# Two-layer model: recurrent mixing, attention, convolutional gated feed-forward, RMS norms

A Trainium2 kernel in Tile, and a series of changes to it. Each change is traced through the code, then its result is given.

The kernel keeps the hidden state transposed, as `KD` = 8 blocks of 128 features by `T` = 512 tokens, and runs `layer0`, `ffn`, `attention`, `ffn` and a final norm. `Weights` streams each packed matrix through the two-slot `stg` stage and splits every unit into an F32R `hi`/`lo` pair from the three-slot pool `wsp`; `mm3` then forms three products per block into one PSUM bank. `norm_add` scales the blocks and gathers their squares, `rms_cols` sums the squares over features by matmul, and `rms_rows` spreads the result over partitions. ScalarE, VectorE and GPSIMD share the elementwise work, and Python generators interleave independent chains of instructions. Tile slots and the dependencies tracked per tile order the engines and the DMAs.

## The inputs

The reference program's inputs, by name, type and shape:

~~~text
x: float32 [1, 512, 1024]
positions: int32 [1, 512]
norm_mix: float32 [2, 1024]
norm_ffn: float32 [2, 1024]
norm_final: float32 [1024]
mix_w_in: float32 [1, 1024, 2560]
mix_w_out: float32 [1, 1024, 1024]
s5_A_re: float32 [1, 32, 64]
s5_A_im: float32 [1, 32, 64]
s5_log_dt: float32 [1, 32]
s5_B_re: float32 [1, 32, 64, 16]
s5_B_im: float32 [1, 32, 64, 16]
s5_C_re: float32 [1, 32, 16, 64]
s5_C_im: float32 [1, 32, 16, 64]
s5_D: float32 [1, 32, 16]
s5_glu_w: float32 [1, 512, 512]
s5_glu_b: float32 [1, 512]
hgrn_gamma: float32 [2, 512]
hgrn_norm: float32 [1, 512]
att_w_qkv: float32 [1, 1024, 4608]
att_w_o: float32 [1, 512, 1024]
ffn_w_in: float32 [2, 1024, 5632]
ffn_conv_w: float32 [2, 3, 5632]
ffn_conv_b: float32 [2, 5632]
ffn_w_out: float32 [2, 2816, 1024]
~~~

## The kernel

This version passes the check below. Parts that the changes do not touch are left out, as marked.

~~~python
import math
from contextlib import ExitStack
import numpy as np
import concourse.bass as bass
import concourse.tile as tile
from concourse import mybir
F32 = mybir.dt.float32
F32R = mybir.dt.float32r
I32 = mybir.dt.int32
AF = mybir.ActivationFunctionType
OP = mybir.AluOpType
D = 1024
T = 512
KD = 8
FF = 2816
NF = FF // 128
EPS = 1e-6
PI = math.pi
INV2PI = 1.0 / (2.0 * PI)
MAGIC = 12582912.0
C1 = 6.28125
C2 = 2.0 * PI - C1
TURN_HI = float(np.float32(INV2PI))
TURN_LO = INV2PI - TURN_HI
TWOPI = 6.283185
NEG = -1e30
BF = mybir.dt.bfloat16
LN2A = 0.693359375
LN2B = math.log(2.0) - LN2A
def _const():
    c = {}
    k = np.arange(128)
    c["meanw"] = np.full((128, 1), 1.0 / D)
    c["sgn"] = np.where(k < 64, -1.0, 1.0)[:, None]
    c["jv"] = np.repeat(np.arange(9.0)[None], 128, 0)
# ... lines 36 to 40 left out
    for l in range(5):
        B = 1 << l
# ... lines 43 to 47 left out
    i = k[:, None]
    c["mask"] = np.where(np.concatenate([k[None] >= i, k[None] <= i, (k[None] <= i) & ((i - k[None]) % 4 == 0)], 1), 0.0, NEG)
    c["freq"] = np.repeat((np.float32(500000.0) ** (-np.arange(8, dtype=np.float32) * 2.0 / 16))[None], 128, 0)
    mask = np.ascontiguousarray(c.pop("mask").astype(np.float32))
    off, cols, n = {}, [], 0
    for name, a in c.items():
        off[name] = (n, n + a.shape[1])
        n += a.shape[1]
        cols.append(a)
    return mask, off, np.ascontiguousarray(np.concatenate(cols, 1).astype(np.float32))
MASK, COFF, CONST = _const()
NC1 = COFF["ident"][1]
class Weights:
    def __init__(self, k, ap, unit, first=0):
        self.k, self.ap, self.unit = k, ap, unit
        self.n = ap.shape[1] // unit
        self.per = max(1, 2048 // unit)
        self.at = 0
        self.stage, self.left, self.i = None, 0, 0
        self.first = first
    def load(self):
        k, u = self.k, self.unit
        n = 1 if self.at < self.first else min(self.per, self.n - self.at)
        self.stage, self.left, self.i = k.wst.tile([128, 2048], F32, name="stg"), n, 0
        k.nc.sync.dma_start(self.stage[:, :n * u], self.ap[:, self.at * u:(self.at + n) * u])
    def next(self):
        k, nc, u = self.k, self.k.nc, self.unit
        if self.left == 0:
            self.load()
        s = self.stage[:, self.i * u:(self.i + 1) * u]
        self.i, self.left = self.i + 1, self.left - 1
        hi = k.wsp.tile([128, 1024], F32R, name="whi")
        lo = k.wsp.tile([128, 1024], F32R, name="wlo")
        nc.scalar.activation(hi[:, :u], s, AF.Copy)
        nc.vector.tensor_tensor(lo[:, :u], s, hi[:, :u].bitcast(F32), op=OP.subtract)
        self.at += 1
        return hi, lo
class Chains:
    def __init__(self):
        self.live = []
    def add(self, chain):
        self.live.append(chain)
    def step(self):
        for c in list(self.live):
            if next(c, self) is self:
                self.live.remove(c)
    def drain(self):
        while self.live:
            self.step()
class Kernel:
    def __init__(self, tc, a, out, dbg=None, stop=None):
        self.tc, self.nc, self.a, self.out = tc, tc.nc, a, out
        self.dbg = dbg or (lambda *x: None)
        self.stop = stop
    def run(self):
        tc, nc = self.tc, self.nc
        with ExitStack() as ctx:
            P = lambda name, bufs=1, **kw: ctx.enter_context(tc.tile_pool(name=name, bufs=bufs, **kw))
            self.cp = P("cp")
            self.wst = P("wst", 2)
            self.wsp = P("wsp", 3)
            self.xp = P("xp")
            self.acc = P("acc", 4, space=bass.MemoryType.PSUM)
            self.aux = P("aux", 4, space=bass.MemoryType.PSUM)
            self.cst = self.cp.tile([128, CONST.shape[1]], F32, name="cst")
            for name, (u, v) in COFF.items():
                setattr(self, name, self.cst[:, u:v])
            self.gn = self.cp.tile([128, 5, KD], F32, name="gn")
            nc.sync.dma_start(self.gn, self.a["gn"])
            self.s5a = self.cp.tile([128, 3, 32], F32, name="s5a")
            nc.scalar.dma_start(self.s5a, self.a["s5a"])
            nc.scalar.dma_start(self.cst[:, :NC1], self.a["cst"][:, :NC1])
            self.ones = self.cp.tile([128, 128], F32, name="ones")
            nc.vector.memset(self.ones, 1.0)
            self.big = P("big")
            self.layer0()
            self.ffn(0, 2)
            self.dbg("h1", self.h)
            self.attention()
            self.dbg("h2", self.h)
            self.ffn(1, 4)
            self.final()
    def mm3(self, pt, sh, sl, mh, ml, first, last):
        mm = self.nc.tensor.matmul
        mm(pt, sh, mh, start=first, stop=False)
        mm(pt, sl, mh, start=False, stop=False)
        mm(pt, sh, ml, start=False, stop=last)
    def split(self, hi, lo, x, hi_out=None, lo_out=None):
        nc = self.nc
        nc.scalar.activation(hi, x, AF.Copy)
        nc.vector.tensor_tensor(lo, x, hi.bitcast(F32), op=OP.subtract)
    def accbank(self):
        return self.acc.tile([128, T], F32, name="pt")
    def auxbank(self):
        return self.aux.tile([128, T], F32, name="px")
    def rsqrt(self, y, x, pool, n):
        V = self.nc.vector
        t = pool.tile([128, n], F32, name="rqt")
        i = pool.tile([128, n], I32, name="rqi")
        V.tensor_scalar(i, x.bitcast(I32), -0.5, 1597463007.0, op0=OP.mult, op1=OP.add)
        g = i.bitcast(F32)
        for s in range(3):
            V.scalar_tensor_tensor(t, g, -0.5, g, op0=OP.mult, op1=OP.mult)
            V.tensor_tensor(t, t, x, op=OP.mult)
            V.scalar_tensor_tensor(y, t, 1.5, g, op0=OP.add, op1=OP.mult)
            g = y
    def norm(self, gi, split=True):
        self.ngi, self.nsplit = gi, split
        if split:
            self.xh = self.xp.tile([128, KD, T], F32R, name="xh")
            self.xl = self.xp.tile([128, KD, T], F32R, name="xl")
        else:
            self.hg = self.xp.tile([128, KD, T], F32, name="xh")
        self.ss = [self.xp.tile([128, T], F32, name=f"ss{i}") for i in range(2)]
    def norm_add(self, i, x, first=False):
        nc = self.nc
        g = self.gn[:, self.ngi, i:i + 1]
        if self.nsplit:
            nc.scalar.activation(self.xh[:, i], x, AF.Copy, scale=g)
            nc.vector.scalar_tensor_tensor(self.xl[:, i], x, g, self.xh[:, i].bitcast(F32), op0=OP.mult, op1=OP.subtract)
        ss = self.ss[i % 2]
        sq = ss if i < 2 else self.xp.tile([128, T], F32, name=f"sq{i % 2}")
        if i % 2 or first:
            nc.scalar.activation(sq, x, AF.Square)
        else:
            nc.gpsimd.tensor_tensor(sq, x, x, op=OP.mult)
        if i > 1:
            (nc.vector if i % 2 or first else nc.gpsimd).tensor_tensor(ss, ss, sq, op=OP.add)
        if not self.nsplit:
            nc.scalar.activation(self.hg[:, i], x, AF.Copy, scale=g)
    def rms_cols(self, classes=False):
        nc, ss = self.nc, self.ss
        n = 8 if classes else 4
        pn = self.auxbank()
        for b in range(n):
            for i in range(2):
                x = ss[i][:, 128 * b:128 * b + 128] if b < 4 else ss[i].rearrange("p (i r) -> p r i", r=4)[:, b - 4]
                nc.tensor.matmul(pn[:, b:b + 1], x, self.meanw, start=(i == 0), stop=(i == 1))
        rc = self.xp.tile([128, 8], F32, name="rc")
        ms = self.xp.tile([128, 8], F32, name="ms")
        nc.vector.tensor_scalar(ms[:, :n], pn[:, :n], EPS, None, op0=OP.add)
        self.rsqrt(rc[:, :n], ms[:, :n], self.xp, n)
        return rc
    def rms_rows(self, rc, copy=True):
        nc = self.nc
        pb = self.auxbank()
        for b in range(4):
            nc.tensor.transpose(pb[:, 128 * b:128 * b + 128], rc[:, b:b + 1].to_broadcast([128, 128]), self.ident)
        if not copy:
            return pb
        rs = self.xp.tile([128, T], F32, name="rs")
        nc.scalar.activation(rs, pb, AF.Copy)
        return rs
    def proj(self, w):
        xh, xl = self.xh, self.xl
        hi, lo = w.next()
        pt = self.accbank()
        for q in range(KD):
            b = slice(128 * q, 128 * q + 128)
            self.mm3(pt, hi[:, b], lo[:, b], xh[:, q], xl[:, q], q == 0, q == KD - 1)
        return pt
    def turns(self, r, x, tmp):
        V = self.nc.vector
        V.tensor_scalar(tmp, x, INV2PI, MAGIC, op0=OP.mult, op1=OP.add)
        V.tensor_scalar(tmp, tmp, -MAGIC, None, op0=OP.add)
        V.scalar_tensor_tensor(r, tmp, -C1, x, op0=OP.mult, op1=OP.add)
        V.scalar_tensor_tensor(r, tmp, -C2, r, op0=OP.mult, op1=OP.add)
        V.tensor_scalar(tmp, r, TURN_HI, None, op0=OP.mult)
        V.scalar_tensor_tensor(r, r, TURN_LO, tmp, op0=OP.mult, op1=OP.add)
        V.tensor_scalar(r, r, 0.5, -0.5, op0=OP.min, op1=OP.max)
    def frac(self, eng, x, tmp):
        eng.tensor_scalar(tmp, x, MAGIC, -MAGIC, op0=OP.add, op1=OP.add)
        eng.tensor_tensor(x, x, tmp, op=OP.subtract)
    def sincos(self, s, c, r, scale=TWOPI):
        A = self.nc.scalar
        A.activation(s, r, AF.Sin, scale=scale)
        A.activation(c, r, AF.Sin, scale=0.5 * TWOPI)
        A.activation(c, c, AF.Square)
        A.activation(c, c, AF.Copy, scale=-2.0, bias=1.0)
    def exp(self, out, x, pool, n):
        V = self.nc.vector
        t = lambda name, d=F32: pool.tile([128, n], d, name=name)
# ... lines 230 to 241 left out
    def layer0(self):
        tc, nc, a = self.tc, self.nc, self.a
        with ExitStack() as ctx:
            P = lambda name, bufs=1, **kw: ctx.enter_context(tc.tile_pool(name=name, bufs=bufs, **kw))
            self.w1, self.nb = P("w10"), 5
            self.wk = wk = P("wk0", 2)
            self.dr = P("dr0", 2, space=bass.MemoryType.DRAM)
            x = self.big.tile([128, KD, T], F32, name="H")
            w = Weights(self, a["w_mix"], 1024, 4)
            for i in range(KD):
                (nc.scalar if i % 2 else nc.sync).dma_start(x[:, i], a["xT"][:, i])
                if i == 0:
                    w.load()
            nc.scalar.dma_start(self.cst[:, NC1:], a["cst"][:, NC1:])
            self.norm(0)
            pu = [self.accbank() for _ in range(4)]
            for kk in range(4):
                hi, lo = w.next()
                for k in ((2 * kk, 2 * kk + 1) if kk < 2 else ()):
                    self.norm_add(k, x[:, k], True)
                for j, m in ([(j, m) for j in range(2) for m in range(4)] if kk < 3 else [(j, m) for m in range(4) for j in range(2)]):
                    q, o = 2 * kk + j, 128 * (2 * m + j)
                    self.mm3(pu[m], hi[:, o:o + 128], lo[:, o:o + 128], self.xh[:, q], self.xl[:, q], q == 0, q == KD - 1)
                if kk == 1:
                    for k in range(4, KD):
                        self.norm_add(k, x[:, k], True)
                if kk == 2:
                    self.rc = self.rms_cols()
                    self.rs = rs = self.rms_rows(self.rc)
            self.u = self.w1.tile([128, 4, T], F32, name="u")
            self.gate = [self.w1.tile([128, T], F32, name=f"gg{h}") for h in range(4)]
            self.v = self.w1.tile([128, 4, T], F32, name="v")
            ch = Chains()
            def gate(h):
                gg = self.gate[h]
                nc.vector.tensor_tensor(gg, self.proj(w), rs, op=OP.mult)
                nc.scalar.activation(gg, gg, AF.Silu)
            with tc.tile_pool(name="s50", bufs=2) as self.s5p, tc.tile_pool(name="s51", bufs=1) as self.s51:
                self.U, st = [], {}
                self.s5_small()
                for ft in range(4):
                    self.s5_in(ft, pu[ft], rs)
                gate(0)
                st[0] = self.s5_setup(0)
# ... lines 286 to 297 left out
            with tc.tile_pool(name="mo", bufs=1) as mo:
                self.mh = mo.tile([128, KD, T], F32R, name="mh")
                self.ml = mo.tile([128, KD, T], F32R, name="ml")
                with tc.tile_pool(name="hg0", bufs=2) as self.hgp, tc.tile_pool(name="hg1", bufs=1) as self.hg1:
# ... lines 302 to 310 left out
                    self.h = h = self.big.tile([128, KD, T], F32, name="H")
# ... lines 312 to 318 left out
    def tmp(self):
        return self.wk.tile([128, T], F32, name="b", bufs=self.nb)
    def hgrn_small(self):
        nc, w1 = self.nc, self.hg1
        V = nc.vector
        t = lambda name, *s: w1.tile([128, *s], F32, name=name)
# ... lines 325 to 355 left out
    def hgrn_head(self, h, pf, pq, rs):
        nc, wk = self.nc, self.hgp
        V, PL, mm = nc.vector, nc.gpsimd, nc.tensor.matmul
        t = lambda name, *s: wk.tile([128, *s], F32, name=name)
# ... lines 360 to 381 left out
        for l in range(9):
            B = 1 << l
# ... lines 384 to 450 left out
    def hgrn_inner(self, h, s1, m):
        nc = self.nc
        V = nc.vector
        V.tensor_tensor(m, s1, self.hmask[:, None, :].to_broadcast([128, 4, 112]), op=OP.mult)
        for l in range(5):
            B = 1 << l
            d = m[:, :, 80:112].rearrange("p c (n two b) -> p c n two b", two=2, b=B)[:, :, :, 1]
            V.tensor_tensor(d, d, m[:, :, 16 * l:16 * l + 16].rearrange("p c (n b) -> p c n b", b=B), op=OP.add)
        for s in range(4):
            r = slice(32 * s, 32 * s + 32)
            nc.gpsimd.tensor_copy(self.attd[h % 2][r, :, r], m[r, :, 80:112])
    def glu(self):
        nc = self.nc
        z = self.big.tile([128, KD, T], F32R, name="H")
        for i in range(4):
            self.split(z[:, i], z[:, 4 + i], self.u[:, i])
        gb = self.w1.tile([128, 4], F32, name="glub")
        nc.scalar.dma_start(gb, self.a["glub"])
        w = Weights(self, self.a["w_glu"], 512)
        for m in range(4):
# ... lines 471 to 481 left out
            yield
    def mix_out(self, w, k0, first):
        nc = self.nc
        for m in range(KD):
# ... lines 486 to 497 left out
    def s5_small(self):
        nc, a, w1 = self.nc, self.a, self.s51
        G = 32
        sp = self.s5a
        z = lambda name, *s: [w1.tile([128, *s], F32, name=f"{name}{i}") for i in range(2)]
        self.bb = w1.tile([128, 8, 48], F32, name="bb")
# ... lines 504 to 508 left out
        self.s5D = w1.tile([128, 4], F32, name="s5D")
        nc.scalar.dma_start(self.s5D, a["s5D"])
        are, aim, ldt = sp[:, 0], sp[:, 1], sp[:, 2]
        t = lambda name, *s: w1.tile([128, *s], F32, name=name)
        dt, la, ph, tmp = t("dt", G), t("la", G), t("ph", G), t("tmp", G)
        V = nc.vector
# ... lines 515 to 555 left out
    def s5_in(self, ft, pt, rs):
        nc = self.nc
        ui = self.u[:, ft].rearrange("p (j m) -> p m j", j=8)
        nc.vector.tensor_tensor(ui, pt.rearrange("p (m j) -> p m j", j=8),
                                rs.rearrange("p (m j) -> p m j", j=8), op=OP.mult)
        d = self.dr.tile([8, 128, 64], F32, name="ud")
        nc.scalar.dma_start(d.rearrange("j p m -> p j m"), self.u[:, ft].rearrange("p (j m) -> p j m", j=8))
        U = self.s51.tile([128, 8, 64], F32, name=f"U{ft}")
        nc.scalar.dma_start(U, d.rearrange("j (c g) m -> (j c) g m", g=8))
        self.U.append(U)
    def s5_setup(self, ft):
        nc, a, wk, w1 = self.nc, self.a, self.s5p, self.s51
        gs = slice(8 * ft, 8 * ft + 8)
        V, PL = nc.vector, nc.gpsimd
        t = lambda name, *s, p=wk: p.tile([128, *s], F32, name=name)
        B = lambda ap, s: ap.to_broadcast([128, *s])
# ... lines 572 to 598 left out
        ca, c_t = self.ca[ft % 2], w1.tile([128, 8, 9, 16], F32, name="g2")
# ... lines 600 to 623 left out
    def s5_chain(self, i, tables):
        if i:
            yield
        yield from self.s5_data(i, tables)
        yield
        tables = self.s5_setup(i + 2)
        yield
        yield from self.s5_data(i + 2, tables)
    def s5_data(self, ft, tables):
        nc = self.nc
        V, PL = nc.vector, nc.gpsimd
        gt, ca, tz, cs, sn, dec = tables
        U = self.U[ft]
# ... lines 637 to 650 left out
        X = self.tmp().rearrange("p (g m) -> p g m", g=8)
# ... lines 652 to 664 left out
        d = self.dr.tile([8, 128, 64], F32, name="yd")
        nc.scalar.dma_start(d.rearrange("i (c g) m -> (i c) (g m)", g=8), ys)
        yb = self.tmp()
        nc.scalar.dma_start(yb.rearrange("p (i m) -> p i m", i=8), d.rearrange("i p m -> p i m"))
        yield
        V.scalar_tensor_tensor(yb, self.u[:, ft], self.s5D[:, ft:ft + 1], yb, op0=OP.mult, op1=OP.add)
        nc.scalar.activation(self.u[:, ft], yb, AF.Gelu_apprx_tanh)
    def ffn(self, layer, gi):
        tc, nc, a, h = self.tc, self.nc, self.a, self.h
        V = nc.vector
        with tc.tile_pool(name="wkf", bufs=2) as self.wk, tc.tile_pool(name="ff1", bufs=1) as p1:
            self.nb = 5
            cw = p1.tile([128, 2 * NF, 4], F32, name="cw")
            nc.scalar.dma_start(cw, a["conv"][:, layer])
            ah = p1.tile([128, NF, T], F32R, name="ah")
            al = p1.tile([128, NF, T], F32R, name="al")
            hus = [p1.tile([128, T + 2], F32, name=f"hu{i}") for i in range(4)]
            for x in hus:
                nc.gpsimd.memset(x[:, 0:2], 0.0)
            w = Weights(self, a[f"w_f{layer}"], 1024)
            ahead = [self.proj(w) for _ in range(3)]
            rs = self.rms_rows(self.rms_cols())
            for j in range(NF):
                half = []
                for s in range(2):
                    f = 2 * j + s
                    x, pt, y = hus[f % 4], ahead.pop(0), self.tmp()
                    if f + 3 < 2 * NF:
                        ahead.append(self.proj(w))
                    V.tensor_tensor(x[:, 2:], pt, rs, op=OP.mult)
                    nc.scalar.activation(y, x[:, 2:], AF.Identity, scale=cw[:, f, 2:3], bias=cw[:, f, 3:4])
                    V.scalar_tensor_tensor(y, x[:, 1:T + 1], cw[:, f, 1:2], y, op0=OP.mult, op1=OP.add)
                    V.scalar_tensor_tensor(y, x[:, 0:T], cw[:, f, 0:1], y, op0=OP.mult, op1=OP.add)
                    half.append(y)
                nc.scalar.activation(half[0], half[0], AF.Silu)
                V.tensor_tensor(half[0], half[0], half[1], op=OP.mult)
                self.split(ah[:, j], al[:, j], half[0])
            w = Weights(self, a[f"w_g{layer}"], 1024)
            self.norm(gi, layer == 0)
            i = 8
            for m in range(KD):
                pt = self.accbank()
                for q in range(NF):
                    if i == 8:
                        (hi, lo), i = w.next(), 0
                    b = slice(128 * i, 128 * i + 128)
                    self.mm3(pt, hi[:, b], lo[:, b], ah[:, q], al[:, q], q == 0, q == NF - 1)
                    i += 1
                V.tensor_tensor(h[:, m], h[:, m], pt, op=OP.add)
                self.norm_add(m, h[:, m])
    def attention(self):
        tc, nc, a, h = self.tc, self.nc, self.a, self.h
        with ExitStack() as ctx:
            P = lambda name, bufs=1, **kw: ctx.enter_context(tc.tile_pool(name=name, bufs=bufs, **kw))
            self.p1, self.wk, self.dr = P("at1"), P("at2", 2), P("drat", 2, space=bass.MemoryType.DRAM)
            p1, self.nb = self.p1, 1
            self.rq = None
            self.rope_tables()
            self.abf = p1.tile([128, 4, 128], BF, name="abf")
            nc.vector.tensor_copy(self.abf[:, 0], self.ident)
            mask = p1.tile([128, 3, 128], F32, name="mask")
            nc.scalar.dma_start(mask, a["mask"])
            nc.vector.tensor_copy(self.abf[:, 1:4], mask)
            self.kp = [[p1.tile([128, T], F32, name=f"kp{i}{e}") for e in range(2)] for i in range(2)]
            for i in range(2):
                for e in range(2):
                    nc.gpsimd.memset(self.kp[i][e], 0.0)
            self.oh = p1.tile([128, 4, T], F32R, name="oh")
            self.ol = p1.tile([128, 4, T], F32R, name="ol")
            w = Weights(self, a["w_qkv"], 768)
            ch = Chains()
            for hp in range(4):
                pair = dict(mx=self.wk.tile([128, 3, 2, 4], F32, name="mx"), nm=self.wk.tile([128, 3, 2, 4], F32, name="nm"),
                            dn=self.wk.tile([128, 3, 2, 4], F32, name="dn"), v=[], p={})
                last = hp == 3
                if last:
                    w = Weights(self, a["w_qkl"], 1024)
                for g in range(3):
                    for qk in self.att_proj(g, w, pair, not last):
                        ch.step()
                    ch.add(self.att_scores(hp, g, pair, qk))
                    if g == 2:
                        ch.add(self.att_merge(hp, pair))
                if last:
                    for _ in self.att_values(w, pair):
                        ch.step()
            for _ in self.att_out(Weights(self, a["w_oa"], 384), 0, 3):
                ch.step()
            ch.drain()
            self.norm(3)
            for m in self.att_out(Weights(self, a["w_ob"], 1024), 3, 1):
                self.norm_add(m, h[:, m])
    def att_out(self, w, k0, n):
        nc, h = self.nc, self.h
        i, per = 0, w.unit // (128 * n)
        for m in range(KD):
            if m % per == 0:
                hi, lo = w.next()
            pt = self.accbank()
            for q in range(n):
                c = 128 * ((m % per) * n + q)
                b = slice(c, c + 128)
                self.mm3(pt, hi[:, b], lo[:, b], self.oh[:, k0 + q], self.ol[:, k0 + q], q == 0, q == n - 1)
            nc.vector.tensor_tensor(h[:, m], h[:, m], pt, op=OP.add)
            yield m
    def rope_tables(self):
        nc, p1 = self.nc, self.p1
        pi = p1.tile([128, 8], I32, name="posi")
        pf = p1.tile([128, 8], F32, name="posf")
        nc.scalar.dma_start(pi, self.a["pos"])
        nc.vector.tensor_copy(pf, pi)
        ang, tmp, sn, cs = (p1.tile([128, 8, 8], F32, name=n) for n in ("rang", "rtmp", "rsn", "rcs"))
        nc.vector.tensor_tensor(ang, pf[:, :, None].to_broadcast([128, 8, 8]),
                                self.freq[:, None, :].to_broadcast([128, 8, 8]), op=OP.mult)
        self.turns(ang, ang, tmp)
        self.sincos(sn, cs, ang)
        self.rsn, self.rcs = sn, cs
    def token_block(self, g, x, q, b):
        return x[:, q, 128 * b:128 * b + 128] if g == 0 else x[:, q].rearrange("p (i r) -> p r i", r=4)[:, b]
    def att_product(self, g, w, n):
        pj = [self.accbank() for _ in range(4)]
        per = w.unit // n
        for u in range(KD // per):
            hi, lo = w.next()
            for j0 in range(0, per, 2):
                for b in range(4):
                    for j in (j0, j0 + 1):
                        q, s = per * u + j, slice(n * j, n * j + n)
                        self.mm3(pj[b][:, 0:n], self.token_block(g, self.xh, q, b), self.token_block(g, self.xl, q, b),
                                 hi[:, s], lo[:, s], q == 0, q == KD - 1)
                if q < KD - 1:
                    yield
        return pj
    def att_values(self, w, pair):
        nc, A, V = self.nc, self.nc.scalar, self.nc.vector
        v = [self.wk.tile([128, 4, 128], F32, name=f"v{g}") for g in range(3)]
        pair["v"] += v
        pj = yield from self.att_product(1, w, 256)
        for b in range(4):
            A.activation(v[1][:, b], pj[b][:, 0:128], AF.Copy, scale=self.rc[:, 4 + b:5 + b])
            V.tensor_scalar(v[2][:, b], pj[b][:, 128:256], self.rc[:, 4 + b:5 + b], None, op0=OP.mult)
        yield
        pt, vt = self.proj(w), self.tmp()
        V.tensor_copy(vt, pt)
        yield
        px = self.auxbank()
        for b in range(4):
            nc.tensor.transpose(px[:, 128 * b:128 * b + 128], vt[:, 128 * b:128 * b + 128], self.ident)
        for b in range(4):
            A.activation(v[0][:, b], px[:, 128 * b:128 * b + 128], AF.Copy, scale=self.rc[:, b:b + 1])
    def att_proj(self, g, w, pair, values):
        nc, wk = self.nc, self.wk
        V, PL, A = nc.vector, nc.gpsimd, nc.scalar
        t = lambda name, *s, **kw: wk.tile([128, *s], F32, name=name, **kw)
        c = 0 if g == 0 else 4
        pj = yield from self.att_product(g, w, 384 if values else 256)
        if self.rq is None:
            self.rc = self.rms_cols(classes=True)
            self.rq = self.p1.tile([128, 8], F32, name="rq")
            nc.vector.tensor_scalar(self.rq, self.rc, 0.125, None, op0=OP.mult)
        rc, rq = self.rc, self.rq
        qk = t("qk", 4, 256)
        for b in range(4):
            A.activation(qk[:, b, 0:128], pj[b][:, 0:128], AF.Copy, scale=rq[:, c + b:c + b + 1])
            V.tensor_scalar(qk[:, b, 128:256], pj[b][:, 128:256], rc[:, c + b:c + b + 1], None, op0=OP.mult)
        if values:
            v = t(f"v{g}", 4, 128)
            for b in range(4):
                A.activation(v[:, b], pj[b][:, 256:384], AF.Copy, scale=rc[:, c + b:c + b + 1])
            pair["v"].append(v)
        hd = qk.rearrange("p b (n d) -> p b n d", d=64)
        x1, x2 = hd[:, :, :, 0:8], hd[:, :, :, 8:16]
        tb = lambda x: x[:, c:c + 4, None, :].to_broadcast([128, 4, 4, 8])
        r1, r2, r3, r4 = (t(n, 4, 4, 8, bufs=1) for n in ("r1", "r2", "r3", "r4"))
        PL.tensor_tensor(r1, x1, tb(self.rcs), op=OP.mult)
        PL.tensor_tensor(r2, x2, tb(self.rsn), op=OP.mult)
        PL.tensor_tensor(r3, x2, tb(self.rcs), op=OP.mult)
        PL.tensor_tensor(r4, x1, tb(self.rsn), op=OP.mult)
        PL.tensor_tensor(x1, r1, r2, op=OP.subtract)
        PL.tensor_tensor(x2, r3, r4, op=OP.add)
        yield qk
    def att_scores(self, hp, g, pair, qk):
        nc, wk = self.nc, self.wk
        V, PL, A, mm = nc.vector, nc.gpsimd, nc.scalar, nc.tensor.matmul
        t = lambda name, *s, **kw: wk.tile([128, *s], F32, name=name, **kw)
        ax = mybir.AxisListType.X
# ... lines 851 to 853 left out
        for n in range(2):
            px = self.auxbank()
            for b in range(4):
                nc.tensor.transpose(px[:, 128 * b:128 * b + 128], qk[:, b, 128 * n:128 * n + 128], self.ident)
            if n == 0:
                V.tensor_copy(qT, px)
            else:
                A.activation(kp[0][0:64], px[0:64], AF.Copy)
                V.tensor_copy(kp[1][64:128], px[64:128])
        yield
# ... lines 864 to 897 left out
    def att_merge(self, hp, pair):
        nc, wk = self.nc, self.wk
        V, PL, A, mm = nc.vector, nc.gpsimd, nc.scalar, nc.tensor.matmul
        t = lambda name, *s, **kw: wk.tile([128, *s], F32, name=name, **kw)
# ... lines 902 to 917 left out
        dc, dnn = self.dr.tile([T, 4], F32, name="dc"), self.dr.tile([T, 4], F32, name="dnn")
# ... lines 919 to 941 left out
        for e in range(2):
            for g in range(3):
                p, wv = ps[g, e], wt[:, g, e]
                if g == 0:
                    V.tensor_tensor(p[:, 0, 128:], p[:, 0, 128:], wv[:, 0:1].to_broadcast([128, 128]), op=OP.mult)
                    V.tensor_tensor(p[:, 1:4], p[:, 1:4], wv[:, 1:4, None].to_broadcast([128, 3, 256]), op=OP.mult)
                    blocks = [(b, j) for b in range(4) for j in range(2) if b or j]
                    src = lambda x: p[:, x[0], 128 * x[1]:128 * x[1] + 128]
                else:
                    PL.tensor_tensor(p, p, wv[:, :, None].to_broadcast([128, 4, 128]), op=OP.mult)
                    blocks = [(b, 0) for b in range(4)]
                    src = lambda x: p[:, x[0]]
                for i in range(0, len(blocks), 4):
                    part = blocks[i:i + 4]
                    px, o = self.auxbank(), t("pT", T, bufs=8)
                    for n, x in enumerate(part):
                        nc.tensor.transpose(px[:, 128 * n:128 * n + 128], src(x), self.ident)
                        pT[g, e, x] = o[:, 128 * n:128 * n + 128]
                    n = 128 * len(part)
                    if flip:
                        V.tensor_copy(o[:, :n], px[:, :n])
                    else:
                        A.activation(o[:, :n], px[:, :n], AF.Copy)
                    flip ^= 1
                yield
        on, oc = self.auxbank(), self.auxbank()
        for b in range(4):
            for e in range(2):
                s, hc = slice(64 * e, 64 * e + 64), slice(128 * b, 128 * b + 128)
                todo = [(on, 0, b - 1 + j, (b, j)) for j in range(2) if b or j]
                for i, (o, g, kb, x) in enumerate(todo):
                    mm(o[s, hc], vs[g][:, kb, s], pT[g, e, x], start=(i == 0), stop=(i == len(todo) - 1))
                for g in (1, 2):
                    mm(oc[s, hc], vs[g][:, b, s], pT[g, e, (b, 0)], start=(g == 1), stop=(g == 2))
        o = self.tmp()
        A.activation(o, on, AF.Copy)
        ov = o.rearrange("p (i r) -> p r i", r=4)
        V.tensor_tensor(ov, oc.rearrange("p (r i) -> p r i", r=4), ov, op=OP.add)
        self.split(self.oh[:, hp], self.ol[:, hp], o)
    def final(self):
        tc, nc, h = self.tc, self.nc, self.h
        with tc.tile_pool(name="wkl", bufs=8) as wk:
            rs = self.rms_rows(self.rms_cols(), copy=False)
            for i in range(KD):
                o = wk.tile([128, T], F32, name="o")
                nc.vector.tensor_tensor(o, self.hg[:, i], rs, op=OP.mult)
                (nc.scalar if i % 2 else nc.sync).dma_start(self.out[:, i], o)
def _blocks(W, ms, ks=None):
    W = np.asarray(W)
    out = []
    for m in ms:
        for k in (ks if ks is not None else range(W.shape[0] // 128)):
            out.append(W[128 * k:128 * k + 128, 128 * m:128 * m + 128])
    return np.concatenate(out, 1)
def _pack(inp):
    f = lambda n: np.asarray(inp[n])
    o = {"cst": CONST, "mask": MASK.reshape(128, 3, 128)}
    o["xT"] = f("x")[0].T.reshape(KD, 128, T).transpose(1, 0, 2)
    g = np.stack([f("norm_mix")[0], f("norm_ffn")[0], f("norm_mix")[1], f("norm_ffn")[1], f("norm_final")])
    o["gn"] = g.reshape(5, KD, 128).transpose(2, 0, 1)
    W = f("mix_w_in")[0]
    perm = np.arange(512).reshape(4, 8, 16).transpose(0, 2, 1).reshape(-1)
    u = W[:, :512][:, perm]
    bl = lambda c: _blocks(W[:, c:c + 128], [0])
    fq = [np.concatenate([bl(1024 + 128 * h), bl(512 + 128 * h)], 1) for h in range(4)]
    v = W[:, 1536:2048].reshape(KD, 128, 512).transpose(1, 0, 2).reshape(128, -1)
    o["w_mix"] = np.concatenate([*[_blocks(u, range(4), (2 * k, 2 * k + 1)) for k in range(4)], _blocks(W[:, 2048:], range(4)), v, *fq], 1)
    o["w_glu"] = _blocks(f("s5_glu_w")[0][perm][:, perm], range(4))
    o["glub"] = f("s5_glu_b")[0][perm].reshape(4, 128).T
    Wo = f("mix_w_out")[0]
    o["w_moa"] = _blocks(Wo[:512][perm], range(KD))
    o["w_mob"] = _blocks(Wo[512:], range(KD))
    o["gamma"] = f("hgrn_gamma").reshape(2, 4, 128).transpose(2, 0, 1)
    o["hng"] = f("hgrn_norm")[0].reshape(4, 128).T
    dup = lambda x: np.concatenate([x, x], 0)
    A = f("s5_A_re")[0], f("s5_A_im")[0], np.repeat(f("s5_log_dt")[0][:, None], 64, 1)
    o["s5a"] = np.stack([dup(x.T) for x in A], 1)
    cat = lambda x, y: np.concatenate([x, y], 0)
    br, bi = (f(n)[0].transpose(1, 0, 2) for n in ("s5_B_re", "s5_B_im"))
    cr, ci = (f(n)[0].transpose(2, 0, 1) for n in ("s5_C_re", "s5_C_im"))
    s5b = np.stack([cat(br, bi), cat(bi, br), cat(cr, ci), cat(ci, cr)], 1)
    o["s5b"] = s5b.reshape(128, 4, 4, 8, 16).transpose(0, 2, 1, 3, 4)
    o["s5D"] = f("s5_D")[0].reshape(512)[perm].reshape(4, 128).T
    order = [x for j in range(NF) for x in (j, NF + j)]
    cw = np.concatenate([f("ffn_conv_w"), f("ffn_conv_b")[:, None]], 1).reshape(2, 4, 2 * NF, 128)
    o["conv"] = cw.transpose(3, 0, 2, 1)[:, :, order]
    for l in range(2):
        o[f"w_f{l}"] = _blocks(f("ffn_w_in")[l], order)
        o[f"w_g{l}"] = _blocks(f("ffn_w_out")[l], range(KD))
    Wq = f("att_w_qkv")[0].reshape(KD, 128, 3, 3, 4, 128)
    Wq = Wq.transpose(1, 4, 3, 0, 2, 5)
    o["w_qkv"] = Wq[:, :3].reshape(128, -1)
    last = Wq[:, 3]
    o["w_qkl"] = np.concatenate([last[:, :, :, :2].reshape(128, -1),
                                 last[:, 1:, :, 2].transpose(0, 2, 1, 3).reshape(128, -1),
                                 last[:, 0, :, 2].reshape(128, -1)], 1)
    Wo = f("att_w_o")[0]
    o["w_oa"] = _blocks(Wo, range(KD), range(3))
    o["w_ob"] = _blocks(Wo, range(KD), [3])
    pos = f("positions")[0]
    o["pos"] = np.concatenate([pos.reshape(4, 128).T, pos.reshape(128, 4)], 1)
    return {k: np.ascontiguousarray(v) for k, v in o.items()}
def kernel(**inputs):
    import concourse.bacc as bacc
    from concourse.bass_utils import run_bass_kernel_spmd
    nc = bacc.Bacc("TRN2", target_bir_lowering=False, num_devices=1)
    arrays = _pack(inputs)
    a = {n: nc.dram_tensor(n, x.shape, mybir.dt.from_np(x.dtype), kind="ExternalInput").ap() for n, x in arrays.items()}
    out = nc.dram_tensor("out", (128, KD, T), F32, kind="ExternalOutput").ap()
    with tile.TileContext(nc) as tc:
        Kernel(tc, a, out).run()
    r = run_bass_kernel_spmd(nc, [arrays], core_ids=[0])
    return np.ascontiguousarray(r.results[0]["out"].transpose(2, 1, 0).reshape(1, T, D))
~~~

## The check

Each version is built for the chip and then run in the instruction-level simulator with its race detector on. The run must end, and the outputs must be finite and agree with the reference within bounds. A version can fail by a data race (a PSUM bank conflict among them), a semaphore race, a deadlock, NaN or inf, wrong values, a read of memory that it has not written, or a refusal by the build. The simulator fills memory that was never written with NaN and refuses most reads of bytes that still belong to an earlier tile. Tile gives a tile its slot at its first write; tiles of one tag take their slots in the order in which the code first writes them, while other ready work may be reordered; a deadlock over slots is found when the kernel is built.

## Change 1, to the kernel above

~~~diff
--- before.py
+++ after.py
@@ -126,7 +126,6 @@
             self.attention()
             self.dbg("h2", self.h)
             self.ffn(1, 4)
-            self.final()
     def mm3(self, pt, sh, sl, mh, ml, first, last):
         mm = self.nc.tensor.matmul
         mm(pt, sh, mh, start=first, stop=False)
@@ -159,39 +158,46 @@
         else:
             self.hg = self.xp.tile([128, KD, T], F32, name="xh")
         self.ss = [self.xp.tile([128, T], F32, name=f"ss{i}") for i in range(2)]
-    def norm_add(self, i, x, first=False):
+    def norm_add(self, i, x, first=False, t=slice(0, T)):
         nc = self.nc
         g = self.gn[:, self.ngi, i:i + 1]
         if self.nsplit:
             nc.scalar.activation(self.xh[:, i], x, AF.Copy, scale=g)
             nc.vector.scalar_tensor_tensor(self.xl[:, i], x, g, self.xh[:, i].bitcast(F32), op0=OP.mult, op1=OP.subtract)
         ss = self.ss[i % 2]
-        sq = ss if i < 2 else self.xp.tile([128, T], F32, name=f"sq{i % 2}")
+        if 1 < i < KD - 1 or t.start == 0 and i == KD - 1:
+            self.sq = self.xp.tile([128, T], F32, name=f"sq{i % 2}")
+        sq = ss if i < 2 else self.sq
         if i % 2 or first:
-            nc.scalar.activation(sq, x, AF.Square)
+            nc.scalar.activation(sq[:, t], x, AF.Square)
         else:
             nc.gpsimd.tensor_tensor(sq, x, x, op=OP.mult)
-        if i > 1:
+        if 1 < i < KD - 1:
             (nc.vector if i % 2 or first else nc.gpsimd).tensor_tensor(ss, ss, sq, op=OP.add)
+        if i == KD - 2:
+            nc.vector.tensor_tensor(ss, ss, self.ss[1], op=OP.add)
+        if i == KD - 1:
+            self.ss[1] = sq
         if not self.nsplit:
-            nc.scalar.activation(self.hg[:, i], x, AF.Copy, scale=g)
-    def rms_cols(self, classes=False):
+            nc.scalar.activation(self.hg[:, i, t], x, AF.Copy, scale=g)
+    def rms_cols(self, blocks=(0, 1, 2, 3)):
         nc, ss = self.nc, self.ss
-        n = 8 if classes else 4
+        u, n = blocks[0], len(blocks)
         pn = self.auxbank()
-        for b in range(n):
-            for i in range(2):
+        for i in range(2):
+            for b in blocks:
                 x = ss[i][:, 128 * b:128 * b + 128] if b < 4 else ss[i].rearrange("p (i r) -> p r i", r=4)[:, b - 4]
-                nc.tensor.matmul(pn[:, b:b + 1], x, self.meanw, start=(i == 0), stop=(i == 1))
+                nc.tensor.matmul(pn[:, b:b + 1], x, self.meanw, start=(i == 0 and b == u), stop=(i == 1 and b == blocks[-1]))
         rc = self.xp.tile([128, 8], F32, name="rc")
         ms = self.xp.tile([128, 8], F32, name="ms")
-        nc.vector.tensor_scalar(ms[:, :n], pn[:, :n], EPS, None, op0=OP.add)
-        self.rsqrt(rc[:, :n], ms[:, :n], self.xp, n)
+        r = slice(u, u + n)
+        nc.vector.tensor_scalar(ms[:, r], pn[:, r], EPS, None, op0=OP.add)
+        self.rsqrt(rc[:, r], ms[:, r], self.xp, n)
         return rc
-    def rms_rows(self, rc, copy=True):
+    def rms_rows(self, rc, copy=True, blocks=(0, 1, 2, 3)):
         nc = self.nc
         pb = self.auxbank()
-        for b in range(4):
+        for b in blocks:
             nc.tensor.transpose(pb[:, 128 * b:128 * b + 128], rc[:, b:b + 1].to_broadcast([128, 128]), self.ident)
         if not copy:
             return pb
@@ -701,17 +707,35 @@
                 self.split(ah[:, j], al[:, j], half[0])
             w = Weights(self, a[f"w_g{layer}"], 1024)
             self.norm(gi, layer == 0)
-            i = 8
-            for m in range(KD):
+            parts = []
+            def block(m, q):
+                n = m * NF + q
+                if n // 8 == len(parts):
+                    parts.append(w.next())
+                hi, lo = parts[n // 8]
+                b = slice(128 * (n % 8), 128 * (n % 8) + 128)
+                return hi[:, b], lo[:, b]
+            for m in range(KD if layer == 0 else KD - 1):
                 pt = self.accbank()
                 for q in range(NF):
-                    if i == 8:
-                        (hi, lo), i = w.next(), 0
-                    b = slice(128 * i, 128 * i + 128)
-                    self.mm3(pt, hi[:, b], lo[:, b], ah[:, q], al[:, q], q == 0, q == NF - 1)
-                    i += 1
+                    self.mm3(pt, *block(m, q), ah[:, q], al[:, q], q == 0, q == NF - 1)
                 V.tensor_tensor(h[:, m], h[:, m], pt, op=OP.add)
                 self.norm_add(m, h[:, m])
+            if layer == 0:
+                return
+            m = KD - 1
+            o = self.xp.tile([128, KD, T], F32, name="xl")
+            pts = [self.accbank() for _ in range(2)]
+            for s in range(2):
+                t = slice(256 * s, 256 * s + 256)
+                for q in range(NF):
+                    self.mm3(pts[s][:, t], *block(m, q), ah[:, q, t], al[:, q, t], q == 0, q == NF - 1)
+                V.tensor_tensor(h[:, m, t], h[:, m, t], pts[s][:, t], op=OP.add)
+                self.norm_add(m, h[:, m, t], t=t)
+                rs = self.rms_rows(self.rms_cols(blocks=(2 * s, 2 * s + 1)), copy=False, blocks=(2 * s, 2 * s + 1))
+                for i in range(0, KD, 2):
+                    V.tensor_tensor(o[:, i:i + 2, t], self.hg[:, i:i + 2, t], rs[:, None, t].to_broadcast([128, 2, 256]), op=OP.mult)
+                    (nc.scalar if i % 4 else nc.sync).dma_start(self.out[:, i:i + 2, t], o[:, i:i + 2, t])
     def attention(self):
         tc, nc, a, h = self.tc, self.nc, self.a, self.h
         with ExitStack() as ctx:
@@ -792,6 +816,10 @@
                         q, s = per * u + j, slice(n * j, n * j + n)
                         self.mm3(pj[b][:, 0:n], self.token_block(g, self.xh, q, b), self.token_block(g, self.xl, q, b),
                                  hi[:, s], lo[:, s], q == 0, q == KD - 1)
+                if self.rq is None and q > KD // 2:
+                    self.rc = self.rms_cols(range(8))
+                    self.rq = self.p1.tile([128, 8], F32, name="rq")
+                    self.nc.vector.tensor_scalar(self.rq, self.rc, 0.125, None, op0=OP.mult)
                 if q < KD - 1:
                     yield
         return pj
@@ -818,10 +846,6 @@
         t = lambda name, *s, **kw: wk.tile([128, *s], F32, name=name, **kw)
         c = 0 if g == 0 else 4
         pj = yield from self.att_product(g, w, 384 if values else 256)
-        if self.rq is None:
-            self.rc = self.rms_cols(classes=True)
-            self.rq = self.p1.tile([128, 8], F32, name="rq")
-            nc.vector.tensor_scalar(self.rq, self.rc, 0.125, None, op0=OP.mult)
         rc, rq = self.rc, self.rq
         qk = t("qk", 4, 256)
         for b in range(4):
~~~

The change folds `final` into the last output block of `ffn` for layer 1, computed in two token halves, combines the square sums earlier in `norm_add`, and issues the attention `rms_cols` inside `att_product`. Two things are to be checked: whether every `hi`/`lo` pair kept in `parts` still holds its slot at its last `mm3`, and whether each column of `pn` sums exactly its own two products under one `start`.

`self.wsp = P("wsp", 3)` gives `whi` and `wlo` three slots each. `block` numbers the 128-column blocks n = 22m + q and takes one pair per eight. In layer 0, and up to m = 6 in layer 1, n only rises, so each pair is finished before the following one is used. The last block, m = 7, spans n = 154 to 175, which is parts 19, 20 and 21; the second half reads those same three again. `w_g1` holds 8 × 22 × 128 = 22528 columns, 22 units, so part 21 is the last and no fourth pair asks for part 19's slot.

`pn` is a [128, 512] fp32 tile, one whole 2 KiB bank. With `i` outermost, `start` is set only for `i == 0 and b == u`. The Trainium skill's page "PSUM — Partial Sum Buffer" says this clears the bank's written bits and that a later matmul overwrites where the bit is clear and adds where it is set. Each column is therefore overwritten by `ss[0]`, blocks 0 to 6, and added to once by `ss[1]`, block 7's `sq`.

Verdict: it passes the check.

Result: the version passed the check.

## Change 2, on top of change 1

~~~diff
--- before.py
+++ after.py
@@ -65,22 +65,32 @@
         self.at = 0
         self.stage, self.left, self.i = None, 0, 0
         self.first = first
-    def load(self):
+    def load(self, parts=1):
         k, u = self.k, self.unit
         n = 1 if self.at < self.first else min(self.per, self.n - self.at)
         self.stage, self.left, self.i = k.wst.tile([128, 2048], F32, name="stg"), n, 0
-        k.nc.sync.dma_start(self.stage[:, :n * u], self.ap[:, self.at * u:(self.at + n) * u])
+        c = n * u // parts
+        for p in range(parts):
+            k.nc.sync.dma_start(self.stage[:, c * p:c * p + c], self.ap[:, self.at * u + c * p:self.at * u + c * p + c])
+            yield
     def next(self):
+        for t in self.split(1):
+            pass
+        return t
+    def split(self, parts):
         k, nc, u = self.k, self.k.nc, self.unit
         if self.left == 0:
-            self.load()
+            for _ in self.load():
+                pass
         s = self.stage[:, self.i * u:(self.i + 1) * u]
         self.i, self.left = self.i + 1, self.left - 1
         hi = k.wsp.tile([128, 1024], F32R, name="whi")
         lo = k.wsp.tile([128, 1024], F32R, name="wlo")
-        nc.scalar.activation(hi[:, :u], s, AF.Copy)
-        nc.vector.tensor_tensor(lo[:, :u], s, hi[:, :u].bitcast(F32), op=OP.subtract)
-        self.at += 1
+        for p in range(parts):
+            c = slice(u * p // parts, u * (p + 1) // parts)
+            nc.scalar.activation(hi[:, c], s[:, c], AF.Copy)
+            nc.vector.tensor_tensor(lo[:, c], s[:, c], hi[:, c].bitcast(F32), op=OP.subtract)
+            yield hi, lo
         return hi, lo
 class Chains:
     def __init__(self):
@@ -113,12 +123,11 @@
             for name, (u, v) in COFF.items():
                 setattr(self, name, self.cst[:, u:v])
             self.gn = self.cp.tile([128, 5, KD], F32, name="gn")
-            nc.sync.dma_start(self.gn, self.a["gn"])
             self.s5a = self.cp.tile([128, 3, 32], F32, name="s5a")
-            nc.scalar.dma_start(self.s5a, self.a["s5a"])
-            nc.scalar.dma_start(self.cst[:, :NC1], self.a["cst"][:, :NC1])
             self.ones = self.cp.tile([128, 128], F32, name="ones")
             nc.vector.memset(self.ones, 1.0)
+            warm = self.cp.tile([128, 1], F32, name="warm")
+            nc.scalar.activation(warm, self.ones[:, 0:1], AF.Copy)
             self.big = P("big")
             self.layer0()
             self.ffn(0, 2)
@@ -254,19 +263,30 @@
             self.dr = P("dr0", 2, space=bass.MemoryType.DRAM)
             x = self.big.tile([128, KD, T], F32, name="H")
             w = Weights(self, a["w_mix"], 1024, 4)
-            for i in range(KD):
-                (nc.scalar if i % 2 else nc.sync).dma_start(x[:, i], a["xT"][:, i])
-                if i == 0:
-                    w.load()
-            nc.scalar.dma_start(self.cst[:, NC1:], a["cst"][:, NC1:])
+            ld = w.load(2)
+            next(ld)
+            sy = nc.sync.dma_start
+            sy(self.gn, a["gn"])
+            sy(x[:, 0], a["xT"][:, 0])
+            for _ in ld:
+                pass
+            sy(x[:, 1], a["xT"][:, 1])
+            sy(self.s5a, a["s5a"])
+            sy(self.cst[:, :NC1], a["cst"][:, :NC1])
+            for i in range(2, KD):
+                sy(x[:, i], a["xT"][:, i])
+            sy(self.cst[:, NC1:], a["cst"][:, NC1:])
             self.norm(0)
             pu = [self.accbank() for _ in range(4)]
             for kk in range(4):
-                hi, lo = w.next()
+                ws = w.split(2 if kk == 0 else 1)
+                hi, lo = next(ws)
                 for k in ((2 * kk, 2 * kk + 1) if kk < 2 else ()):
                     self.norm_add(k, x[:, k], True)
+                    for _ in ws:
+                        pass
                 for j, m in ([(j, m) for j in range(2) for m in range(4)] if kk < 3 else [(j, m) for m in range(4) for j in range(2)]):
-                    q, o = 2 * kk + j, 128 * (2 * m + j)
+                    q, o = 2 * kk + j, 128 * (4 * j + m)
                     self.mm3(pu[m], hi[:, o:o + 128], lo[:, o:o + 128], self.xh[:, q], self.xl[:, q], q == 0, q == KD - 1)
                 if kk == 1:
                     for k in range(4, KD):
@@ -1002,14 +1022,6 @@
         ov = o.rearrange("p (i r) -> p r i", r=4)
         V.tensor_tensor(ov, oc.rearrange("p (r i) -> p r i", r=4), ov, op=OP.add)
         self.split(self.oh[:, hp], self.ol[:, hp], o)
-    def final(self):
-        tc, nc, h = self.tc, self.nc, self.h
-        with tc.tile_pool(name="wkl", bufs=8) as wk:
-            rs = self.rms_rows(self.rms_cols(), copy=False)
-            for i in range(KD):
-                o = wk.tile([128, T], F32, name="o")
-                nc.vector.tensor_tensor(o, self.hg[:, i], rs, op=OP.mult)
-                (nc.scalar if i % 2 else nc.sync).dma_start(self.out[:, i], o)
 def _blocks(W, ms, ks=None):
     W = np.asarray(W)
     out = []
@@ -1029,7 +1041,7 @@
     bl = lambda c: _blocks(W[:, c:c + 128], [0])
     fq = [np.concatenate([bl(1024 + 128 * h), bl(512 + 128 * h)], 1) for h in range(4)]
     v = W[:, 1536:2048].reshape(KD, 128, 512).transpose(1, 0, 2).reshape(128, -1)
-    o["w_mix"] = np.concatenate([*[_blocks(u, range(4), (2 * k, 2 * k + 1)) for k in range(4)], _blocks(W[:, 2048:], range(4)), v, *fq], 1)
+    o["w_mix"] = np.concatenate([*[_blocks(u, range(4), [k]) for k in range(8)], _blocks(W[:, 2048:], range(4)), v, *fq], 1)
     o["w_glu"] = _blocks(f("s5_glu_w")[0][perm][:, perm], range(4))
     o["glub"] = f("s5_glu_b")[0][perm].reshape(4, 128).T
     Wo = f("mix_w_out")[0]
~~~

The change makes `Weights.load` and `split` generators that work in parts, moves the opening loads to the sync queue in a new order, repacks `w_mix`, adds `warm`, and deletes `final`. Two things are to be checked: whether the offset `128 * (4 * j + m)` selects the block that `_pack` puts there, and whether `self.at` names the next unread unit at every `load`.

`_pack` now emits `_blocks(u, range(4), [k])` for each k, four blocks m = 0 to 3 per k. A unit of 1024 columns holds eight blocks: k = 2kk first, then k = 2kk + 1. Block (j, m) of unit kk thus starts at 128 × (4j + m), which is the offset that `o` takes. The packing and the reader agree.

`self.at` is set to 0 in `__init__`, and the line `self.at += 1`, which stood in `next`, is gone; no other printed line changes it. `load` slices `self.ap` from `self.at * u`, so each load starts at column 0. For `w_mix` the test `self.at < self.first` is 0 < 4 at every load, so n = 1 and every stage is unit 0. At kk = 1 the products for q = 2 and 3 use the weights of k = 0 and 1, and so on through kk = 3, and `gate(0)` receives unit 0 as well. In `ffn`, `w_f0` has `per` = 2, so units 0 and 1 recur for all 44 values of f. Each of these loads is legal and reads initialised data; the matrices multiplied are simply the wrong ones.

Verdict: it gives wrong values.

Result: the version gave wrong values.

~~~text
output 0 (1, 512, 1024): relative error 1.409e+00 (under 2e-2 is asked for); farthest at (0, 403, 52): 15.225552558898926 for -45.60638427734375
~~~

## Change 3, on top of change 1

This one passes the check and is taken as given; later changes start from it.

~~~diff
--- before.py
+++ after.py
@@ -1002,14 +1002,6 @@
         ov = o.rearrange("p (i r) -> p r i", r=4)
         V.tensor_tensor(ov, oc.rearrange("p (r i) -> p r i", r=4), ov, op=OP.add)
         self.split(self.oh[:, hp], self.ol[:, hp], o)
-    def final(self):
-        tc, nc, h = self.tc, self.nc, self.h
-        with tc.tile_pool(name="wkl", bufs=8) as wk:
-            rs = self.rms_rows(self.rms_cols(), copy=False)
-            for i in range(KD):
-                o = wk.tile([128, T], F32, name="o")
-                nc.vector.tensor_tensor(o, self.hg[:, i], rs, op=OP.mult)
-                (nc.scalar if i % 2 else nc.sync).dma_start(self.out[:, i], o)
 def _blocks(W, ms, ks=None):
     W = np.asarray(W)
     out = []
~~~

## Change 4, on top of change 3

~~~diff
--- before.py
+++ after.py
@@ -65,22 +65,33 @@
         self.at = 0
         self.stage, self.left, self.i = None, 0, 0
         self.first = first
-    def load(self):
+    def load(self, parts=1):
         k, u = self.k, self.unit
         n = 1 if self.at < self.first else min(self.per, self.n - self.at)
         self.stage, self.left, self.i = k.wst.tile([128, 2048], F32, name="stg"), n, 0
-        k.nc.sync.dma_start(self.stage[:, :n * u], self.ap[:, self.at * u:(self.at + n) * u])
+        c = n * u // parts
+        for p in range(parts):
+            k.nc.sync.dma_start(self.stage[:, c * p:c * p + c], self.ap[:, self.at * u + c * p:self.at * u + c * p + c])
+            yield
     def next(self):
+        for t in self.split(1):
+            pass
+        return t
+    def split(self, parts):
         k, nc, u = self.k, self.k.nc, self.unit
         if self.left == 0:
-            self.load()
+            for _ in self.load():
+                pass
         s = self.stage[:, self.i * u:(self.i + 1) * u]
         self.i, self.left = self.i + 1, self.left - 1
         hi = k.wsp.tile([128, 1024], F32R, name="whi")
         lo = k.wsp.tile([128, 1024], F32R, name="wlo")
-        nc.scalar.activation(hi[:, :u], s, AF.Copy)
-        nc.vector.tensor_tensor(lo[:, :u], s, hi[:, :u].bitcast(F32), op=OP.subtract)
         self.at += 1
+        for p in range(parts):
+            c = slice(u * p // parts, u * (p + 1) // parts)
+            nc.scalar.activation(hi[:, c], s[:, c], AF.Copy)
+            nc.vector.tensor_tensor(lo[:, c], s[:, c], hi[:, c].bitcast(F32), op=OP.subtract)
+            yield hi, lo
         return hi, lo
 class Chains:
     def __init__(self):
@@ -113,12 +124,11 @@
             for name, (u, v) in COFF.items():
                 setattr(self, name, self.cst[:, u:v])
             self.gn = self.cp.tile([128, 5, KD], F32, name="gn")
-            nc.sync.dma_start(self.gn, self.a["gn"])
             self.s5a = self.cp.tile([128, 3, 32], F32, name="s5a")
-            nc.scalar.dma_start(self.s5a, self.a["s5a"])
-            nc.scalar.dma_start(self.cst[:, :NC1], self.a["cst"][:, :NC1])
             self.ones = self.cp.tile([128, 128], F32, name="ones")
             nc.vector.memset(self.ones, 1.0)
+            warm = self.cp.tile([128, 1], F32, name="warm")
+            nc.scalar.activation(warm, self.ones[:, 0:1], AF.Copy)
             self.big = P("big")
             self.layer0()
             self.ffn(0, 2)
@@ -254,19 +264,30 @@
             self.dr = P("dr0", 2, space=bass.MemoryType.DRAM)
             x = self.big.tile([128, KD, T], F32, name="H")
             w = Weights(self, a["w_mix"], 1024, 4)
-            for i in range(KD):
-                (nc.scalar if i % 2 else nc.sync).dma_start(x[:, i], a["xT"][:, i])
-                if i == 0:
-                    w.load()
-            nc.scalar.dma_start(self.cst[:, NC1:], a["cst"][:, NC1:])
+            ld = w.load(2)
+            next(ld)
+            sy = nc.sync.dma_start
+            sy(self.gn, a["gn"])
+            sy(x[:, 0], a["xT"][:, 0])
+            for _ in ld:
+                pass
+            sy(x[:, 1], a["xT"][:, 1])
+            sy(self.s5a, a["s5a"])
+            sy(self.cst[:, :NC1], a["cst"][:, :NC1])
+            for i in range(2, KD):
+                sy(x[:, i], a["xT"][:, i])
+            sy(self.cst[:, NC1:], a["cst"][:, NC1:])
             self.norm(0)
             pu = [self.accbank() for _ in range(4)]
             for kk in range(4):
-                hi, lo = w.next()
+                ws = w.split(2 if kk == 0 else 1)
+                hi, lo = next(ws)
                 for k in ((2 * kk, 2 * kk + 1) if kk < 2 else ()):
                     self.norm_add(k, x[:, k], True)
+                    for _ in ws:
+                        pass
                 for j, m in ([(j, m) for j in range(2) for m in range(4)] if kk < 3 else [(j, m) for m in range(4) for j in range(2)]):
-                    q, o = 2 * kk + j, 128 * (2 * m + j)
+                    q, o = 2 * kk + j, 128 * (4 * j + m)
                     self.mm3(pu[m], hi[:, o:o + 128], lo[:, o:o + 128], self.xh[:, q], self.xl[:, q], q == 0, q == KD - 1)
                 if kk == 1:
                     for k in range(4, KD):
@@ -1021,7 +1042,7 @@
     bl = lambda c: _blocks(W[:, c:c + 128], [0])
     fq = [np.concatenate([bl(1024 + 128 * h), bl(512 + 128 * h)], 1) for h in range(4)]
     v = W[:, 1536:2048].reshape(KD, 128, 512).transpose(1, 0, 2).reshape(128, -1)
-    o["w_mix"] = np.concatenate([*[_blocks(u, range(4), (2 * k, 2 * k + 1)) for k in range(4)], _blocks(W[:, 2048:], range(4)), v, *fq], 1)
+    o["w_mix"] = np.concatenate([*[_blocks(u, range(4), [k]) for k in range(8)], _blocks(W[:, 2048:], range(4)), v, *fq], 1)
     o["w_glu"] = _blocks(f("s5_glu_w")[0][perm][:, perm], range(4))
     o["glub"] = f("s5_glu_b")[0][perm].reshape(4, 128).T
     Wo = f("mix_w_out")[0]
~~~

The change makes `Weights.load` and `split` generators that work in parts, with `self.at += 1` ahead of the loop in `split`, reorders the opening loads onto the sync queue, repacks `w_mix`, and adds `warm`. Two things are to be checked: whether each `ws` in `layer0` has written all of `hi` and `lo` that its `mm3` calls read, and whether the offset `128 * (4 * j + m)` matches the new packing.

At kk = 0 the stage is already full: `ld` issued columns 0 to 511 and 512 to 1023 of unit 0, and `self.left` is 1. `split(2)` writes columns 0 to 511 of `hi` and `lo` at `next(ws)`; the loop `for _ in ws:` after `norm_add(0, ...)` writes 512 to 1023, before the first `mm3` in the code. At kk = 1 to 3 `parts` is 1, so the slice is 0 to 1024 and the first `next(ws)` writes everything. At kk = 2 and 3 the loop over `()` never resumes `ws`, but `self.at += 1` stands ahead of the `yield`. `self.at` is 1, 2, 3 and 4 after the four units, and the loads at kk = 1 to 3 start at units 1, 2 and 3.

The new packing puts four blocks m for k = 2kk, then four for k = 2kk + 1, in each 1024-column unit, so block (j, m) starts at 128 × (4j + m). `gn`, `s5a`, both parts of `cst` and all eight `x` blocks are loaded in code ahead of their readers, whose waits follow from the tiles.

Verdict: it passes the check.

Result: the version passed the check.

## Change 5, on top of change 3

~~~diff
--- before.py
+++ after.py
@@ -65,21 +65,32 @@
         self.at = 0
         self.stage, self.left, self.i = None, 0, 0
         self.first = first
-    def load(self):
+    def load(self, parts=1):
         k, u = self.k, self.unit
         n = 1 if self.at < self.first else min(self.per, self.n - self.at)
         self.stage, self.left, self.i = k.wst.tile([128, 2048], F32, name="stg"), n, 0
-        k.nc.sync.dma_start(self.stage[:, :n * u], self.ap[:, self.at * u:(self.at + n) * u])
+        c = n * u // parts
+        for p in range(parts):
+            k.nc.sync.dma_start(self.stage[:, c * p:c * p + c], self.ap[:, self.at * u + c * p:self.at * u + c * p + c])
+            yield
     def next(self):
+        for t in self.split(1):
+            pass
+        return t
+    def split(self, parts):
         k, nc, u = self.k, self.k.nc, self.unit
         if self.left == 0:
-            self.load()
+            for _ in self.load():
+                pass
         s = self.stage[:, self.i * u:(self.i + 1) * u]
         self.i, self.left = self.i + 1, self.left - 1
         hi = k.wsp.tile([128, 1024], F32R, name="whi")
         lo = k.wsp.tile([128, 1024], F32R, name="wlo")
-        nc.scalar.activation(hi[:, :u], s, AF.Copy)
-        nc.vector.tensor_tensor(lo[:, :u], s, hi[:, :u].bitcast(F32), op=OP.subtract)
+        for p in range(parts):
+            c = slice(u * p // parts, u * (p + 1) // parts)
+            nc.scalar.activation(hi[:, c], s[:, c], AF.Copy)
+            nc.vector.tensor_tensor(lo[:, c], s[:, c], hi[:, c].bitcast(F32), op=OP.subtract)
+            yield hi, lo
         self.at += 1
         return hi, lo
 class Chains:
@@ -113,12 +124,11 @@
             for name, (u, v) in COFF.items():
                 setattr(self, name, self.cst[:, u:v])
             self.gn = self.cp.tile([128, 5, KD], F32, name="gn")
-            nc.sync.dma_start(self.gn, self.a["gn"])
             self.s5a = self.cp.tile([128, 3, 32], F32, name="s5a")
-            nc.scalar.dma_start(self.s5a, self.a["s5a"])
-            nc.scalar.dma_start(self.cst[:, :NC1], self.a["cst"][:, :NC1])
             self.ones = self.cp.tile([128, 128], F32, name="ones")
             nc.vector.memset(self.ones, 1.0)
+            warm = self.cp.tile([128, 1], F32, name="warm")
+            nc.scalar.activation(warm, self.ones[:, 0:1], AF.Copy)
             self.big = P("big")
             self.layer0()
             self.ffn(0, 2)
@@ -254,19 +264,30 @@
             self.dr = P("dr0", 2, space=bass.MemoryType.DRAM)
             x = self.big.tile([128, KD, T], F32, name="H")
             w = Weights(self, a["w_mix"], 1024, 4)
-            for i in range(KD):
-                (nc.scalar if i % 2 else nc.sync).dma_start(x[:, i], a["xT"][:, i])
-                if i == 0:
-                    w.load()
-            nc.scalar.dma_start(self.cst[:, NC1:], a["cst"][:, NC1:])
+            ld = w.load(2)
+            next(ld)
+            sy = nc.sync.dma_start
+            sy(self.gn, a["gn"])
+            sy(x[:, 0], a["xT"][:, 0])
+            for _ in ld:
+                pass
+            sy(x[:, 1], a["xT"][:, 1])
+            sy(self.s5a, a["s5a"])
+            sy(self.cst[:, :NC1], a["cst"][:, :NC1])
+            for i in range(2, KD):
+                sy(x[:, i], a["xT"][:, i])
+            sy(self.cst[:, NC1:], a["cst"][:, NC1:])
             self.norm(0)
             pu = [self.accbank() for _ in range(4)]
             for kk in range(4):
-                hi, lo = w.next()
+                ws = w.split(2 if kk == 0 else 1)
+                hi, lo = next(ws)
                 for k in ((2 * kk, 2 * kk + 1) if kk < 2 else ()):
                     self.norm_add(k, x[:, k], True)
+                    for _ in ws:
+                        pass
                 for j, m in ([(j, m) for j in range(2) for m in range(4)] if kk < 3 else [(j, m) for m in range(4) for j in range(2)]):
-                    q, o = 2 * kk + j, 128 * (2 * m + j)
+                    q, o = 2 * kk + j, 128 * (4 * j + m)
                     self.mm3(pu[m], hi[:, o:o + 128], lo[:, o:o + 128], self.xh[:, q], self.xl[:, q], q == 0, q == KD - 1)
                 if kk == 1:
                     for k in range(4, KD):
@@ -1021,7 +1042,7 @@
     bl = lambda c: _blocks(W[:, c:c + 128], [0])
     fq = [np.concatenate([bl(1024 + 128 * h), bl(512 + 128 * h)], 1) for h in range(4)]
     v = W[:, 1536:2048].reshape(KD, 128, 512).transpose(1, 0, 2).reshape(128, -1)
-    o["w_mix"] = np.concatenate([*[_blocks(u, range(4), (2 * k, 2 * k + 1)) for k in range(4)], _blocks(W[:, 2048:], range(4)), v, *fq], 1)
+    o["w_mix"] = np.concatenate([*[_blocks(u, range(4), [k]) for k in range(8)], _blocks(W[:, 2048:], range(4)), v, *fq], 1)
     o["w_glu"] = _blocks(f("s5_glu_w")[0][perm][:, perm], range(4))
     o["glub"] = f("s5_glu_b")[0][perm].reshape(4, 128).T
     Wo = f("mix_w_out")[0]
~~~

The change makes `Weights.load` and `split` generators that work in parts, with `self.at += 1` after the loop in `split`, reorders the opening loads onto the sync queue, repacks `w_mix`, and adds `warm`. Two things are to be checked: whether `self.at` has advanced by one for each unit taken through `ws` in `layer0`, and whether the offset `128 * (4 * j + m)` matches the new packing.

`split` has `self.at += 1` behind the loop that yields, so the line runs only when a caller resumes the generator past its last `yield`. At kk = 0 and 1 the `for _ in ws:` loop does that, and `self.at` reaches 2. At kk = 2 the tuple of k is empty: `next(ws)` loads unit 2, splits it and stops at the `yield`. The name `ws` is then rebound, the old generator is closed there, and `self.at` stays 2. At kk = 3 `self.left` is 0, `load` finds `self.at` 2, below `first`, and reads unit 2 again. This `ws` is not resumed either. `gate(0)` goes through `next`, loads with `self.at` still 2, and receives unit 2 where unit 4 was packed for it.

Each unit packs four blocks m for k = 2kk, then four for k = 2kk + 1, so 128 × (4j + m) is the right place inside a unit. The unit itself is wrong: at kk = 3 the blocks q = 6 and 7 of `xh` and `xl` meet the weights of k = 4 and 5, and every later reader of `w_mix` lags two units.

Verdict: it gives wrong values.

Result: the version gave wrong values.

~~~text
output 0 (1, 512, 1024): relative error 1.404e+00 (under 2e-2 is asked for); farthest at (0, 17, 611): -32.695743560791016 for 30.078678131103516
~~~
